# A change to a kernel

A Trainium2 kernel in raw Bass. Each change is traced through the code before it is run; then its result is given, and at the end why.

## The inputs

From the reference program:

~~~python
D_MODEL = 1024
BATCH = 1
SEQ = 512
DEPTH = 1
HEAD_DIM = 64
FOX_HEADS = 8
NSA_HEADS = 8
NSA_KV_GROUPS = 2
NSA_REP = NSA_HEADS // NSA_KV_GROUPS
CMP_BLOCK = 32
CMP_STRIDE = 16
CMP_HIDDEN = 256
SLC_BLOCK = 64
SLC_TOPK = 16
WINDOW = 512
Q_BLOCK = 128
REL_BUCKETS = 32
REL_MAX_DIST = 128
D_FF = 4 * D_MODEL
RMS_EPS = 1e-6
NEG_INF = -1e30
FORCED_SCORE = 1e4
SCALE = HEAD_DIM ** -0.5
FOX_W = FOX_HEADS * HEAD_DIM
NSA_W = NSA_HEADS * HEAD_DIM
KV_W = NSA_KV_GROUPS * HEAD_DIM
IN_SPLITS = (FOX_W, FOX_W, FOX_W, FOX_HEADS,
             NSA_W, KV_W, KV_W, KV_W, KV_W, KV_W, KV_W, 3 * NSA_HEADS,
             D_MODEL, D_MODEL)
IN_WIDTH = sum(IN_SPLITS)
GRID_W = 64
CTX_LEN = 256
N_HEADS = 8
N_KV_HEADS = 2
HEAD_DIM_2 = 128
ROPE_THETA = 10000.0
CONV_DIM = 512
CONV_WIDTH = 31
FFN_DIM = 2816
FFN_CONV_WIDTH = 3
EPS = 1e-6
Q_DIM = N_HEADS * HEAD_DIM_2
KV_DIM = N_KV_HEADS * HEAD_DIM_2
IN_DIM = Q_DIM + 2 * KV_DIM + 2 * CONV_DIM + 2 * D_MODEL
def setup_inputs(seed=0):
    out = dict(first_inputs(seed))
    for name, value in second_inputs(seed + 1).items():
        if name != "x":
            out[name + "_2"] = value
    return out
def setup_inputs(seed=0):
    import zlib
    import numpy as np
    out = dict(_drawn_inputs(seed))
    spreads = {}
    factors = {'g_attn': 3.253,
     'cmp_pe_k': 6.225,
     'ctx_2': 8.0,
     'c_ctx_2': 3.549,
     'b_mod_2': 2.823,
     'norm1_g_2': 8.0,
     'q_norm_g_2': 8.0,
     'k_norm_g_2': 8.0,
     'conv_dw_b_2': 22.118,
     'conv_ln_g_2': 34.257,
     'conv_ln_b_2': 33.24,
     'norm2_g_2': 8.0,
     'ffn_dw_b_2': 23.131,
     'final_g_2': 9.161}
    for name, (base, spread) in spreads.items():
        noise = np.random.default_rng([zlib.crc32(name.encode()), seed]).standard_normal(out[name].shape)
        drawn = base * np.exp(spread * noise) if base else spread * noise
        out[name] = __import__('jax').numpy.asarray(drawn.astype(out[name].dtype))
    for name, factor in factors.items():
        out[name] = (out[name] * factor).astype(out[name].dtype)
    return out
~~~

## The kernel

This version passes the check below. Parts that the changes do not touch are left out, as marked.

~~~python
from contextlib import ExitStack
import numpy as np
import concourse.bass as bass
from concourse import mybir
F32 = mybir.dt.float32
F32R = mybir.dt.float32r
ALU = mybir.AluOpType
ACT = mybir.ActivationFunctionType
AX = mybir.AxisListType.X
P = 128
T = 512
D = 1024
KT = D // P
NT = T // P
FOX_PAIRS = 4
# ... lines 16 to 19 left out
CW = 32
# ... lines 21 to 28 left out
FFN_T = 22
EPS = 1e-6
NEG = -1e30
S8 = 8.0
SC2 = 128.0 ** -0.5
RING = 4
AHEAD = 2
# ... lines 36 to 41 left out
V_AT, V_ALL = {}, 0
for _n, _w in V_SPEC:
    V_AT[_n] = V_ALL
    V_ALL += _w
GROUPS = [("fox_qk", 8), ("fox_v", 4), ("nsa_a", 4), ("mix", 16), ("gate", 16), ("branch", 8),
# ... lines 47 to 53 left out
BASE, PANELS = {}, 0
for _n, _w in GROUPS:
    BASE[_n] = PANELS
    PANELS += _w
COUNT = dict(GROUPS)
def build(nc, a, out):
# ... lines 60 to 63 left out
    def place(name, shape, dt, at=None):
        n = int(np.prod(shape[1:]))
        n = (n + 7) // 8 * 8
        if at is None:
            at = mark["at"]
            mark["at"] += n
        assert at + n <= room, (name, at, n, room)
        return nc.alloc_sbuf_tensor_at(name, list(shape), dt, offset=base0 + 4 * at)
    raw = place("raw", [P, RING, 8, P], F32)
    w_hi = place("w_hi", [P, RING, 8, P], F32R)
    w_lo = place("w_lo", [P, RING, 8, P], F32R, 0)
    h_hi = place("h_hi", [P, KT, T], F32R)
    h_lo = place("h_lo", [P, KT, T], F32R)
# ... lines 77 to 80 left out
    cst_r = place("cst_r", [P, 2 * P], F32R)
# ... lines 82 to 85 left out
    tmp_v = place("tmp_v", [P, 2, T], F32)
    tmp_s = place("tmp_s", [P, 2, T], F32)
    small_at = mark["at"]
    small = place("small", [P, 736], F32)
# ... lines 90 to 124 left out
    rs1 = place("rs1", [P, T], F32, tmp_at + 1536)
    sm = {"at": small_at}
    def sml(name, shape, dt=F32):
        t = place(name, shape, dt, sm["at"])
        sm["at"] += (int(np.prod(shape[1:])) + 7) // 8 * 8
        assert sm["at"] <= small_at + 632, (name, sm["at"] - small_at)
        return t
    vc_hi = place("vc_hi", [CW, P], F32R, cmp_at + 5120)
    vc_lo = place("vc_lo", [CW, P], F32R, cmp_at + 5248)
    kc_hi = sml("kc_hi", [P, CW], F32R)
    kc_lo = sml("kc_lo", [P, CW], F32R)
    gate_t = sml("gate_t", [P, NT, 24])
    c_q8 = sml("c_q8", [P, NT, 8])
# ... lines 138 to 140 left out
    factor = sml("factor", [P, 3, 4])
    factor2 = sml("factor2", [P, 3, 4])
    p_cmp = [sml("p_cmp0", [P, NT, CW]), sml("p_cmp1", [P, NT, CW]), place("p_cmp2", [P, NT, CW], F32, cmp_at + 5376)]
    hid_c = place("hid_c", [P, 2, 64], F32, cmp_at + 5504)
    tab = sml("tab", [32, 8])
    bf = sml("bf", [8, 1])
    silu_c = place("silu_c", [P, 16], F32, small_at + 632)
# ... lines 148 to 153 stand in the diff
    mod_x = place("mod_x", [P, 2 * D], F32, pool + 14336)
    wm = place("wm", [P, 2, 3 * D], F32, pool + 16384)
    x_ctx = place("x_ctx", [P, KT, CTX], F32, pool)
    q2_hi = place("q2_hi", [P, H2, T], F32R, pool)
    q2_lo = place("q2_lo", [P, H2, T], F32R, pool + 4096)
    k2_hi = place("k2_hi", [P, KV2, KEYS2], F32R, pool + 8192)
    k2_lo = place("k2_lo", [P, KV2, KEYS2], F32R, pool + 9728)
    v2_hi = place("v2_hi", [P, 6, KV2 * P], F32R, pool + 11264)
    v2_lo = place("v2_lo", [P, 6, KV2 * P], F32R, pool + 12800)
    hc_hi = place("hc_hi", [P, KT, CTX], F32R, pool + 14336)
    hc_lo = place("hc_lo", [P, KT, CTX], F32R, pool + 16384)
# ... lines 165 to 178 left out
    ps = nc.alloc_psum_tensor("ps", [P, 8, T], F32)
# ... lines 180 to 183 left out
    def sem(name):
        if name not in sems:
            sems[name] = nc.alloc_semaphore(name)
        return sems[name]
    landed = [sem(f"panel_landed_{s}") for s in range(RING)]
    hi_ready = sem("panel_hi_ready")
    lo_ready = sem("panel_lo_ready")
    used = sem("panel_used")
    bank_free = sem("bank_free")
# ... lines 193 to 200 left out
    def done(n):
        return n + 1 + RING
# ... lines 203 to 205 left out
    inst = [("fox", p, h, None) for p in range(FOX_PAIRS) for h in range(2)]
# ... lines 207 to 209 left out
    NI = len(inst)
    big_of, turn_of, first_turn, n_turn, n_big, n_small = [], [], [], 0, 0, 0
# ... lines 212 to 218 left out
    def pair_of(s):
        return inst[s][1] + (0 if inst[s][0] == "fox" else FOX_PAIRS)
    def head_of(s):
        return 2 * pair_of(s) + inst[s][2]
    def head_end(s):
        return s + 1 == NI or head_of(s + 1) != head_of(s)
# ... lines 225 to 228 left out
    def turns(s):
        return [0] if inst[s][0] == "cmp" else list(range(NT))
    def turned(s, j):
        return 0 <= s < NI and j in turns(s)
    SB_AT = [0, P, 3 * P, 6 * P]
    def scores_of(s, t):
        if inst[s][0] == "cmp":
            w = 8 * t + 7
# ... lines 237 to 244 stand in the diff
            if j in seen:
                pt_wait[first_turn[s] + j] = seen[j] + 1
            seen[j] = first_turn[s] + j
    UNITS, PAIRS = 2 * H2, KEYS2 // (2 * P)
    def s2(e):
        b = 2 * (1 - e)
        return ps[:, b:b + 2, :].rearrange("p b n -> p (b n)")
    block = ctx.enter_context(nc.Block())
    def loop(eng, group, body):
        last = BASE[group] + COUNT[group] == total
        n = COUNT[group] // RING - last
        if n == 1:
            for u in range(RING):
                body(0, u, True)
        elif n > 1:
            with eng.Fori(0, n) as i:
                for u in range(RING):
                    body(i, u, True)
        if last:
            for u in range(RING):
                body(n, u, u + AHEAD < RING)
    @block.sync
    def _(sp):
        sp.dma_start(vec[:], a["vectors"]).then_inc(in_v, 16)
        for f in range(4):
            sp.dma_start(X[:, 2 * f:2 * f + 2, :], a["x"][:, 2 * f:2 * f + 2, :]).then_inc(in_x[f], 16)
            if f == 0:
                sp.dma_start(raw[:, 0], a["panels"][0]).then_inc(landed[0], 16)
        sp.dma_start(cst[:, 0:C_EARLY], a["consts"][:, 0:C_EARLY]).then_inc(in_c, 16)
        for u in range(1, RING):
            sp.dma_start(raw[:, u], a["panels"][u]).then_inc(landed[u], 16)
        if total > RING:
            with sp.Fori(1, total // RING) as i:
                for u in range(RING):
                    sp.wait_ge(used, i * RING + (u + 1))
# ... lines 280 to 284 left out
        sp.wait_ge(sem("out_stored"), 16 * KT)
    @block.gpsimd
    def _(gp):
# ... lines 288 to 300 left out
        for n in range(16):
            if n == 8:
                gp.wait_ge(sem("rel_stored"), 16)
            if n >= 2:
# ... lines 305 to 307 left out
                else:
                    gp.wait_ge(sem("scored"), 4 * (8 + 3 * (m - 8) + 3))
# ... lines 310 to 315 left out
        gp.wait_ge(used, done(BASE["branch"] + 7))
        gp.dma_start(X[:], a["x"]).then_inc(sem("x_reloaded"), 16)
        for n in range(16):
            c, part, i = n // 4, n // 2 % 2, n % 2
            if n == 0:
                gp.wait_ge(used, done(BASE["out"] - 1))
# ... lines 322 to 327 left out
        gp.wait_ge(used, done(BASE["ff2_3"] + 7))
        gp.dma_start(x_ctx[:], a["ctx"]).then_inc(sem("ctx_loaded"), 16)
        gp.wait_ge(sem("ctx_loaded"), 16)
        for f in range(KT):
# ... lines 332 to 335 left out
            else:
                gp.wait_ge(sem("ctx_acc"), f)
                gp.tensor_tensor(c_acc[:], c_acc[:], c_sq[:, f % 2, :], ALU.add).then_inc(sem("ctx_acc"), 1)
        gp.wait_ge(sem("ctx_acc"), KT)
        gp.wait_ge(bank_free, BASE["kv2"] + 4 + 2)
        for f in range(CONV_T):
            for n, tap in enumerate(range(DVE_TAPS, TAPS)):
                x, w = u_pad[:, f, tap:tap + T], vcol("dw_w", f * TAPS + tap)
                if n == 0:
                    gp.tensor_scalar(conv[:, f, :], x, w, vcol("dw_b", f), ALU.mult, ALU.add).then_inc(sem("pool_tap"), 1)
                else:
# ... lines 347 to 349 left out
                    gp.tensor_tensor(conv[:, f, :], conv[:, f, :], conv_p[:], ALU.add).then_inc(sem("pool_tap"), 1)
    @block.scalar
    def _(act):
        step = {"n": 0}
        def split_hi(i, u, group):
            slot, turn = (u + AHEAD) % RING, (u + AHEAD) // RING
            act.wait_ge(landed[slot], (i + (BASE[group] // RING + turn + 1)) * 16)
            act.wait_ge(used, i * RING + (BASE[group] + u + AHEAD + 1))
            act.activation(w_hi[:, slot], raw[:, slot], ACT.Copy).then_inc(hi_ready, 1)
# ... lines 359 to 381 left out
        def panel_hi(n):
            act.wait_ge(landed[n % RING], 16 * (n // RING + 1))
            act.wait_ge(used, n + 1)
            act.activation(w_hi[:, n % RING], raw[:, n % RING], ACT.Copy).then_inc(hi_ready, 1)
        def hi_of_tmp(group, dst, total_f, part="_val"):
            def body(i, u, ahead):
                split_hi(i, u, group) if ahead else None
                act.wait_ge(sem(group + part), i * RING + (u + 1))
                act.activation(dst[:, bass.ds(i * RING + u, 1), :], tmp_v[:, u % 2:u % 2 + 1, :], ACT.Copy)\
                   .then_inc(sem(group + "_hi"), 1)
            loop(act, group, body)
        act.wait_ge(in_v, 16)
        for f in range(KT):
            act.wait_ge(in_x[f // 2], 16)
            act.activation(h_hi[:, f, :], X[:, f, :], ACT.Copy, scale=vcol("g_attn", f)).then_inc(n_hi, 1)
            act.wait_ge(n_acc, f - 1) if f > 1 else None
            act.activation(tmp_v[:, f % 2, :], X[:, f, :], ACT.Square).then_inc(n_sq, 1)
            if f in (2, 7):
                m = 0 if f == 2 else 1
                act.wait_ge(landed[m], 16)
                act.activation(w_hi[:, m], raw[:, m], ACT.Copy).then_inc(hi_ready, 1)
        act.wait_ge(in_c, 16)
        act.wait_ge(n_sum, 1)
        act.activation(rs1[:], ps[:, 4, :], ACT.Sqrt, scale=1.0 / D, bias=eps).then_inc(n_rms, 1)
        hi_of_tmp("fox_qk", q_hi, 8)
        act.activation(cst_r[:, 0:P], cst[:, C_ID:C_ID + P], ACT.Copy).then_inc(setup, 1)
        act.activation(cst_r[:, P:2 * P], cst[:, C_MASK:C_MASK + P], ACT.Copy).then_inc(setup, 1)
        def v_out(t_sem, at, views):
# ... lines 410 to 416 left out
        for m in range(4):
# ... lines 418 to 423 left out
            if m == 1:
                act.wait_ge(sem("gate_n_val"), 1)
                act.activation(sig_n[:], tmp_v[0:24, 0, :], ACT.Sigmoid).then_inc(sem("gate_n"), 1)
            if m in (2, 3):
                act.wait_ge(sem("blk_ready"), m - 1)
                act.activation(blk_hi[m - 2], blk_f[:], ACT.Copy).then_inc(sem("blk_hi_done"), 1)
        def cmp_sums(kv):
            act.wait_ge(used, done(BASE["mix"] + 8 * kv + 7))
            act.activation(hsum[:, kv, :], ps[:, 2 + kv, 0:256], ACT.Copy).then_inc(sem("cmp_sums"), 1)
# ... lines 433 to 437 left out
        for n in range(16):
            panel_hi(BASE["mix"] + n + AHEAD)
            if n in (0, 2):
                act.wait_ge(sem("kn_val"), n // 2 + 1)
                act.activation(kn_hi[:, n // 2, :], tmp_v[:, n // 2, :], ACT.Copy).then_inc(sem("kn_hi_done"), 1)
# ... lines 443 to 446 left out
            if n >= 8 and n % 2 == 0:
                k = n // 2 - 4
                act.wait_ge(sem("nsa_q_val"), k + 1)
                act.activation(nq_hi[:, k, :], tmp_v[:, k % 2, :], ACT.Copy).then_inc(sem("nsa_q_hi"), 1)
# ... lines 451 to 459 left out
        def fox_bias(s):
            act.wait_ge(sem(f"bias_loaded_{s % 2}"), 16 * (s // 2 + 1))
            if s >= 3:
                act.wait_ge(sem("turned"), first_turn[s - 3] + NT)
# ... lines 464 to 467 left out
        def exp(s, t):
# ... lines 469 to 472 left out
            buf, w = scores_of(s, t)
            act.activation(buf, buf, ACT.Exp, bias=neg_max[:, s % 3, t:t + 1],
                           accum_out=row_sum[:, s % 3, t:t + 1]).then_inc(sem("exp_done"), 1)
        def hi_turn(s, j):
# ... lines 477 to 480 left out
            if r in pt_wait:
                act.wait_ge(sem("pv_done"), pt_wait[r])
            rows, at, w = pt_shape(s, j)
            act.activation(pt_hi[0:rows, at:at + w], ps[0:rows, 4 + r % 2, 0:w], ACT.Copy).then_inc(sem("pt_hi_done"), 1)
        def o_hi(s):
            p, half = pair_of(s), inst[s][2]
            r = slice(64 * half, 64 * half + 64)
            act.wait_ge(sem("pv_done"), first_turn[s] + len(turns(s)))
            dst = q_hi[r, p, :] if p < FOX_PAIRS else nq_hi[r, p - FOX_PAIRS, :]
            act.activation(dst, ps[r, 6 + half, :], ACT.Copy).then_inc(sem("o_hi_done"), 1)
# ... lines 491 to 495 left out
        act.activation(vc_hi[:], ps[0:CW, 7, P:2 * P], ACT.Copy).then_inc(sem("vc_hi_done"), 1)
        for s in range(NI + 3):
            exp(s - 1, 0)
            exp(s - 1, 1)
            hi_turn(s - 2, 0)
            exp(s - 1, 2)
            exp(s - 1, 3)
# ... lines 503 to 520 stand in the diff
        for c in range(4):
            g = f"ff1_{c}"
            def body(i, u, ahead):
                split_hi(i, u, g) if ahead else None
                act.wait_ge(used, i * RING + done(BASE[g] + u))
                act.activation(tmp_s[:, u % 2, :], ps[:, u % 2, :], ACT.Relu).then_inc(sem("relu_done"), 1)
                act.wait_ge(sem("relu_squared"), i * RING + (8 * c + u + 1))
                act.activation(f_hi[:, bass.ds(i * RING + u, 1), :], tmp_v[:, u % 2:u % 2 + 1, :], ACT.Copy)\
                   .then_inc(sem("f_hi_done"), 1)
            loop(act, g, body)
            only_split(f"ff2_{c}")
        norm("final1", X, T, None, None)
        norm("norm2", X, T, h_hi, 0)
        act.wait_ge(sem("ctx_sum"), 1)
        act.activation(c_rstd[:], ps[:, 5, :CTX], ACT.Sqrt, scale=1.0 / D, bias=eps).then_inc(sem("ctx_rms"), 1)
        def glu(i, u, ahead):
            split_hi(i, u, "glu") if ahead else None
            act.wait_ge(used, i * RING + done(BASE["glu"] + u))
            if u % 2:
                act.activation(tmp_s[:, u // 2, :], ps[:, 1, :], ACT.Sigmoid).then_inc(sem("glu_sig"), 1)
            act.wait_ge(sem("ctx_val"), i * RING + (u + 1))
            act.activation(hc_hi[:, bass.ds(i * RING + u, 1), :], tmp_v[:, u % 2:u % 2 + 1, :CTX], ACT.Identity,
                           bias=mod[:, bass.ds(i * RING + (48 + u), 1)]).then_inc(sem("ctx_hi"), 1)
        loop(act, "glu", glu)
        def k_squares(u):
            act.wait_ge(used, done(BASE["kv2"] + u))
            for m, (bank, N) in enumerate([(u, T), (2 + u, CTX)]):
                act.activation(tmp_s[:, m, :N], ps[:, bank, :N], ACT.Square).then_inc(sem("h_sq"), 1)
                act.activation(kg[:, m, :N], ps[:, bank, :N], ACT.Copy, scale=vcol("k_g")).then_inc(sem("h_gained"), 1)
            act.wait_ge(sem("h_gained"), 2 * u + 2)
            act.sem_inc(bank_free, 1)
        def k_tail(u):
            act.wait_ge(sem("h_aux"), u + 1)
            act.activation(rstd[:], ps[:, 4, :], ACT.Sqrt, scale=1.0 / P, bias=eps).then_inc(sem("h_rms"), 1)
            act.activation(sq_acc[:, :CTX], ps[:, 6, :CTX], ACT.Sqrt, scale=1.0 / P, bias=eps).then_inc(sem("h_rms"), 1)
            for m, (dst, N) in enumerate([(k2_hi[:, u, CTX:KEYS2], T), (k2_hi[:, u, 0:CTX], CTX)]):
                act.wait_ge(sem("h_val"), 2 * u + m + 1)
                act.activation(dst, tmp_v[:, m, :N], ACT.Copy).then_inc(sem("h_hi_done"), 1)
        def v_hi2(g):
            act.wait_ge(sem("v2_turned"), 2 * g + 1)
            act.activation(v2_hi[:, 2:6, g * P:(g + 1) * P], ps[:, 4 + 2 * g, :].rearrange("p (t n) -> p t n", n=P),
                           ACT.Copy).then_inc(sem("v2_hi_done"), 1)
            act.wait_ge(sem("v2_turned"), 2 * g + 2)
            act.activation(v2_hi[:, 0:2, g * P:(g + 1) * P], ps[:, 5 + 2 * g, 0:CTX].rearrange("p (t n) -> p t n", n=P),
                           ACT.Copy).then_inc(sem("v2_hi_done"), 1)
# ... lines 566 to 575 left out
        def q2_squares(m):
            act.wait_ge(used, done(BASE["q2"] + m))
            act.activation(tmp_s[:, m % 2, :], ps[:, m % 2, :], ACT.Square).then_inc(sem("q_sq"), 1)
            act.activation(qg[:, m % 2, :], ps[:, m % 2, :], ACT.Copy, scale=vcol("q_g")).then_inc(sem("q_gained"), 1)
            act.wait_ge(sem("q_gained"), m + 1)
            act.sem_inc(bank_free, 1)
        def q2_tail(m):
# ... lines 583 to 585 left out
            act.activation(q2_hi[:, m, :], tmp_v[:, 0, :], ACT.Copy).then_inc(sem("q_hi_done"), 1)
# ... lines 587 to 600 left out
        def hi_turn2(w, j):
            if 0 <= w < UNITS:
# ... lines 603 to 606 left out
                act.activation(pt2_hi[:, r % 2, :], ps[:, 4 + r % 2, :], ACT.Copy).then_inc(sem("pt2_hi_done"), 1)
        def o2_hi(h):
            act.wait_ge(sem("pv2_done"), 2 * PAIRS * (h + 1))
            act.activation(q2_hi[:, h, :], ps[:, 6 + h % 2, :], ACT.Copy).then_inc(sem("o2_hi_done"), 1)
# ... lines 611 to 619 left out
        def gate2(i, u, ahead):
            split_hi(i, u, "gate2") if ahead else None
            act.wait_ge(used, i * RING + done(BASE["gate2"] + u))
# ... lines 623 to 649 left out
        at = 0
        for c in range(3):
            g = f"up_{c}"
            def up(i, u, ahead):
# ... lines 654 to 656 left out
                if u % 2 == 0:
                    act.activation(tmp_s[:, b, :], ps[:, 0, :], ACT.Identity,
                                   scale=vec[:, bass.ds(f + (V_AT["ffn_w"] + FFN_T), 1)],
# ... lines 660 to 670 left out
    def _(dve):
# ... lines 672 to 676 left out
        def split_lo(i, u, group):
            slot = (u + AHEAD) % RING
            dve.wait_ge(hi_ready, i * RING + (BASE[group] + u + AHEAD + 1))
            dve.tensor_tensor(w_lo[:, slot], raw[:, slot], w_hi[:, slot].bitcast(F32), ALU.subtract).then_inc(lo_ready, 1)
# ... lines 681 to 737 left out
        def panel_lo(n):
            dve.wait_ge(hi_ready, n + 1)
            dve.tensor_tensor(w_lo[:, n % RING], raw[:, n % RING], w_hi[:, n % RING].bitcast(F32), ALU.subtract)\
               .then_inc(lo_ready, 1)
        dve.sem_inc(used, RING)
# ... lines 743 to 745 left out
        dve.memset(blk_f[:].rearrange("p j (g c) -> p (j g) c", c=CW)[:, :, NCB:CW], 0.0).then_inc(setup, 1)
        dve.wait_ge(in_v, 16)
        for f in range(KT):
            dve.wait_ge(n_hi, f + 1)
            dve.scalar_tensor_tensor(h_lo[:, f, :], X[:, f, :], vcol("g_attn", f), h_hi[:, f, :].bitcast(F32),
                                     ALU.mult, ALU.subtract).then_inc(n_lo, 1)
# ... lines 752 to 754 left out
            else:
                dve.wait_ge(n_acc, f)
                dve.tensor_tensor(sq_acc[:], sq_acc[:], tmp_v[:, f % 2, :], ALU.add).then_inc(n_acc, 1)
            if f in (2, 7):
                m = 0 if f == 2 else 1
                dve.wait_ge(hi_ready, m + 1)
                dve.tensor_tensor(w_lo[:, m], raw[:, m], w_hi[:, m].bitcast(F32), ALU.subtract).then_inc(lo_ready, 1)
# ... lines 762 to 764 left out
        def v_copy(j, group, m):
            dve.wait_ge(used, done(BASE[group] + m))
            if j >= 2:
                dve.wait_ge(sem("v_turned"), j - 1)
            dve.tensor_tensor(tmp_v[:, j % 2, :], ps[:, m % 2, :], rs1[:], ALU.mult).then_inc(bank_free, 1)
# ... lines 770 to 779 left out
        for m in range(4):
            panel_lo(BASE["nsa_a"] + m + AHEAD)
            dve.wait_ge(used, done(BASE["nsa_a"] + m))
            if m == 0:
                dve.tensor_tensor(zf[:], ps[0:8, 0, :], rs1[0:8, :], ALU.mult).then_inc(bank_free, 1)
                dve.wait_ge(bank_free, BASE["nsa_a"] + 1 + 2)
                dve.tensor_scalar(zf[:], zf[:], bf[:, 0:1], None, ALU.add).then_inc(sem("forget_z"), 1)
# ... lines 787 to 791 left out
                dve.tensor_tensor_scan(cum[:], lf_a[:], zf[:], 0.0, ALU.mult, ALU.add).then_inc(sem("c_summed"), 1)
            if m == 1:
                dve.tensor_tensor(tmp_v[0:24, 0, :], ps[0:24, 1, :], rs1[0:24, :], ALU.mult).then_inc(sem("gate_n_val"), 1)
# ... lines 795 to 816 left out
        for n in range(16):
# ... lines 818 to 825 left out
            if n % 2 == 0:
                dve.wait_ge(used, done(BASE["mix"] + n))
            if n in (0, 2):
                k = n // 2
                dve.tensor_tensor(tmp_v[:, k, :], ps[:, k, :], rs1[:], ALU.mult).then_inc(sem("kn_val"), 1)
# ... lines 831 to 833 left out
            if n in (4, 6):
                j = n // 2 + 2
                dve.tensor_tensor(tmp_v[:, j % 2, :], ps[:, j % 2, :], rs1[:], ALU.mult).then_inc(bank_free, 1)
            if n in (6, 8):
                v_out(n // 2 + 1, v_dst(vn_hi, n // 2 + 1), v_dst(vn_lo, n // 2 + 1))
            if n >= 8 and n % 2 == 0:
                k = n // 2 - 4
                dve.wait_ge(sem("v_turned"), min(k, 1) + 5)
                dve.tensor_tensor(tmp_v[:, k % 2, :], ps[:, k % 2, :], rs1[:], ALU.mult).then_inc(sem("nsa_q_val"), 1)
                dve.wait_ge(sem("nsa_q_hi"), k + 1)
                dve.tensor_tensor(nq_lo[:, k, :], tmp_v[:, k % 2, :], nq_hi[:, k, :].bitcast(F32), ALU.subtract)\
                   .then_inc(bank_free, 1)
            if n == 15:
                dve.wait_ge(sem("kc_hi_done"), 2)
                for g in range(2):
                    dve.tensor_tensor(kc_lo[64 * g:64 * g + 64, :], ps[64 * g:64 * g + 64, 6, P + CW * g:P + CW * g + CW],
                                      kc_hi[64 * g:64 * g + 64, :].bitcast(F32), ALU.subtract).then_inc(sem("kc_lo_done"), 1)
            if n % 2:
                dve.wait_ge(bank_free, BASE["mix"] + n + 2)
                dve.sem_inc(bank_free, 1)
        dve.wait_ge(sem("gate_t_ready"), 1)
        dve.wait_ge(sem("vc_hi_done"), 1)
        dve.tensor_tensor(vc_lo[:], ps[0:CW, 7, P:2 * P], vc_hi[:].bitcast(F32), ALU.subtract).then_inc(sem("vc_lo_done"), 1)
        def score_room(s):
            kind = inst[s][0]
            if kind == "fox":
                dve.wait_ge(sem("fox_bias"), NT * (s + 1))
            else:
                n = load_of(s)
                dve.wait_ge(sem(f"bias_loaded_{n % 2}"), 16 * (n // 2 + 1))
                prev = [r for r in range(s) if (inst[r][0] == "cmp") == (kind == "cmp")]
                if len(prev) >= 3:
                    dve.wait_ge(sem("turned"), first_turn[prev[-3]] + len(turns(prev[-3])))
        def score(s, t):
            if s >= NI:
                return
            if t == 0:
# ... lines 871 to 877 stand in the diff
                c0 = T - P - t * P + CMP_BLOCK - 1
# ... lines 879 to 885 stand in the diff
                dve.wait_ge(sem("scored"), NT * (s + 1))
                dve.tensor_scalar(neg_max[:, s % 3, :], row_max[:, s % 3, :], -1.0, None, ALU.mult)\
                   .then_inc(sem("neg_max_ready"), 1)
        def normalize(s):
            if not 0 <= s < NI:
                return
            kind, p, half, b = inst[s]
            dve.wait_ge(sem("exp_done"), NT * (s + 1))
            f = factor[:, s % 3, :]
            chain(dve.reciprocal(f, row_sum[:, s % 3, :]))
            if b is not None:
# ... lines 897 to 900 left out
                if kind == "cmp":
                    chain(dve.tensor_tensor(f[:, 0:1], f[:, 0:1], cst[:, C_ROW:C_ROW + 1], ALU.mult))
            for t in range(NT):
                buf, w = scores_of(s, t)
                last = dve.tensor_scalar(buf, buf, f[:, t:t + 1], None, ALU.mult)
            last.then_inc(sem("normed"), 1)
        def lo_turn(s, j):
            if not turned(s, j):
                return
            rows, at, w = pt_shape(s, j)
            r = first_turn[s] + j
            dve.wait_ge(sem("pt_hi_done"), r + 1)
            dve.tensor_tensor(pt_lo[0:rows, at:at + w], ps[0:rows, 4 + r % 2, 0:w],
                              pt_hi[0:rows, at:at + w].bitcast(F32), ALU.subtract).then_inc(sem("pt_lo_done"), 1)
        def o_lo(s):
            p, half = pair_of(s), inst[s][2]
            r = slice(64 * half, 64 * half + 64)
            hi, lo = (q_hi, q_lo) if p < FOX_PAIRS else (nq_hi, nq_lo)
# ... lines 919 to 956 stand in the diff
                split_lo(i, u, group) if ahead else None
                dve.wait_ge(used, i * RING + done(BASE[group] + u))
                x = X[:, bass.ds(i * RING + u, 1), :]
                if gain is None:
                    dve.tensor_tensor(x, ps[:, u % 2:u % 2 + 1, :], x, ALU.add).then_inc(bank_free, 1)
                else:
                    dve.scalar_tensor_tensor(x, ps[:, u % 2:u % 2 + 1, :], mod[:, bass.ds(i * RING + (gain + u), 1)], x,
                                             ALU.mult, ALU.add).then_inc(bank_free, 1)
            loop(dve, group, body)
# ... lines 966 to 968 left out
        norm("norm_mlp", X, T, h_hi, h_lo, gain_of("g_mlp"), None)
# ... lines 970 to 986 left out
        for c in range(4):
# ... lines 988 to 1000 left out
            def ff2(i, u, ahead):
                split_lo(i, u, g2) if ahead else None
                mod_sums(c, 1, i, u)
                dve.wait_ge(used, i * RING + done(BASE[g2] + u))
                x = X[:, bass.ds(i * RING + u, 1), :]
                dve.tensor_tensor(x, ps[:, u % 2:u % 2 + 1, :], x, ALU.add).then_inc(bank_free, 1)
# ... lines 1007 to 1027 left out
        def glu(i, u, ahead):
# ... lines 1029 to 1039 left out
            dve.scalar_tensor_tensor(hc_lo[:, bass.ds(n, 1), :], tmp_v[:, u % 2:u % 2 + 1, :CTX], mod[:, bass.ds(n + 48, 1)],
                                     hc_hi[:, bass.ds(n, 1), :].bitcast(F32), ALU.add, ALU.subtract).then_inc(sem("ctx_lo"), 1)
# ... lines 1042 to 1061 left out
        def v_copy2(g):
            dve.wait_ge(used, done(BASE["kv2"] + 2 + g))
# ... lines 1064 to 1234 left out
    def _(pe):
        ident, ones = cst[:, C_ID:C_ID + P], cst[:, C_ONE:C_ONE + P]
        def panel(i, u, group, out, blocks, hi, lo, N=T, ready=None, last=True, first=True, free=None):
            if first:
                pe.wait_ge(lo_ready, i * RING + (BASE[group] + u + 1))
# ... lines 1240 to 1247 left out
            if last:
                ins.then_inc(used, 1)
        ALL = [(k, k) for k in range(KT)]
        def panels(group, ready=None, hi=h_hi, lo=h_lo, blocks=ALL):
            loop(pe, group, lambda i, u, ahead: panel(i, u, group, ps[:, u % 2, :], blocks, hi, lo, ready=ready))
# ... lines 1253 to 1259 left out
        for m in range(8):
            i, u = divmod(m, RING)
            panel(i, u, "fox_qk", ps[:, u % 2, :], ALL, h_hi, h_lo, ready=lambda k: (n_lo, k + 1))
            if m == 0:
                pe.wait_ge(in_c, 16)
                pe.wait_ge(n_acc, KT)
# ... lines 1266 to 1293 left out
        def compress(n):
            kv, c = divmod(n // 2, 4)
            pe.wait_ge(lo_ready, BASE["mix"] + n + 1)
# ... lines 1297 to 1302 left out
            ins.then_inc(used, 1)
        def fold(kv):
            pe.wait_ge(in_c2, 16)
            pe.wait_ge(sem("cmp_sums"), kv + 1)
            for f in range(2):
                ins = pe.matmul(ps[:, 6 + kv, 64 * f:64 * f + 64], hsum[:, kv, f * P:(f + 1) * P], cst[:, C_FOLD:C_FOLD + 64],
                                start=True, stop=True)
            ins.then_inc(sem("cmp_folded"), 1)
# ... lines 1311 to 1318 left out
        for n in range(16):
# ... lines 1320 to 1331 left out
            if n == 10:
                fold(0)
# ... lines 1334 to 1339 left out
        def keys_of(s):
            kind, p, half, b = inst[s]
            r = slice(64 * half, 64 * half + 64)
            if kind == "fox":
                return q_hi[r, p, :], q_lo[r, p, :], q_hi[r, 4 + p, :], q_lo[r, 4 + p, :]
            if kind == "cmp":
                return nq_hi[r, p, :], nq_lo[r, p, :], kc_hi[r, :], kc_lo[r, :]
            n = 0 if kind == "slc" else 1
            return nq_hi[r, p, :], nq_lo[r, p, :], kn_hi[r, n, :], kn_lo[r, n, :]
        def qk(s, t):
            if s >= NI:
# ... lines 1351 to 1366 stand in the diff
            if not turned(s, j):
                return
            if j == 0:
                pe.wait_ge(sem("normed"), s + 1)
            r = first_turn[s] + j
            if r >= 2:
                pe.wait_ge(sem("pt_lo_done"), r - 1)
            if inst[s][0] == "cmp":
                for t in range(NT):
                    ins = pe.transpose(ps[0:CW, 4 + r % 2, t * P:(t + 1) * P], p_cmp[big_of[s]][:, t, :], ident)
            else:
                for t in range(j, NT):
# ... lines 1379 to 1381 left out
        def pv(s, j):
            if not turned(s, j):
                return
            kind, p, half, b = inst[s]
            r = first_turn[s] + j
            rows, at, w = pt_shape(s, j)
            if kind == "fox":
                vh, vl = v_hi[:, j, p * P:(p + 1) * P], v_lo[:, j, p * P:(p + 1) * P]
            elif kind == "cmp":
                vh, vl = vc_hi[:], vc_lo[:]
            else:
                n = 0 if kind == "slc" else 1
                vh, vl = vn_hi[:, n, j], vn_lo[:, n, j]
            out = ps[:, 6 + half, T - w:T]
            begin = head_start(s) and j == 0
            end = head_end(s) and j == turns(s)[-1]
            if begin and head_of(s) >= 2:
                pe.wait_ge(sem("o_done"), head_of(s) - 1)
            pe.wait_ge(sem("pt_lo_done"), r + 1)
            pe.matmul(out, vh, pt_hi[0:rows, at:at + w], start=begin, stop=False, skip_group_check=True)
# ... lines 1402 to 1407 stand in the diff
        for s in range(NI + 2):
            if s == 1:
                fold(1)
                pe.wait_ge(sem("cmp_hidden"), 2)
                for g in range(2):
                    for f in range(2):
                        ins = pe.matmul(ps[0:CW, 7, P + 64 * g:P + 64 * g + 64], hid_c[:, f, CW * g:CW * g + CW], w2v[:, f, :],
                                        start=f == 0, stop=f == 1)
                ins.then_inc(sem("cmp_v_out"), 1)
            if s == 2:
# ... lines 1418 to 1435 stand in the diff
            panel(i, u, "branch", ps[:, b, :], [(k, k) for k in range(4)], q_hi, q_lo, last=False)
            panel(i, u, "branch", ps[:, b + 1, :], [(4 + k, k) for k in range(4)], nq_hi, nq_lo, first=False)
        loop(pe, "branch", branch)
        panels("out", evacuated("branch"))
        column_sum("norm_mlp", T)
        for c in range(4):
            panels(f"ff1_{c}", normed("norm_mlp"))
            panels(f"ff2_{c}", evacuated(f"ff1_{c}"), f_hi, f_lo)
# ... lines 1444 to 1449 left out
        pe.wait_ge(sem("ctx_acc"), KT)
# ... lines 1451 to 1455 left out
        pe.wait_ge(sem("ctx_lo"), KT + 1)
# ... lines 1457 to 1574 left out
def host_layout(i):
# ... lines 1576 to 1585 left out
    cut = np.cumsum([512, 512, 512, 8, 512, 128, 128, 128, 128, 128, 128, 24, D, D])[:-1]
# ... lines 1587 to 1589 left out
    cmp = [g[n][0].reshape(4, 4, P, 2, P).transpose(0, 2, 1, 3, 4).reshape(4, P, 8, P) for n in ("cmp_w1_k", "cmp_w1_v")]
# ... lines 1591 to 1593 left out
            .reshape(16, P, KT, P), "gate": tiles(np.concatenate([ga, gb], 1)),
            "branch": np.concatenate([tiles(g["w_br_fox"][0], 4), tiles(br_n, 4)], 2), "out": tiles(g["w_out"][0])}
# ... lines 1596 to 1606 left out
    up, down, at = g["w_up_2"][0], g["w_down_2"][0], 0
# ... lines 1608 to 1615 left out
    panels = np.concatenate([part[n] for n, _ in GROUPS])
# ... lines 1617 to 1675 left out
~~~

## The check

Each version is built for the chip and then run in the instruction-level simulator with its race detector on. The run must end, and the outputs must be finite and agree with the reference within bounds. A version can fail by a data race, a semaphore race, a deadlock, NaN or inf, wrong values, a read of memory that it has not written, or a refusal by the build. The simulator fills memory that was never written with NaN and refuses most reads of bytes that still belong to an earlier tile.

## Change 1, to the kernel above

~~~diff
--- before.py
+++ after.py
@@ -148,6 +148,11 @@
     mod = place("mod", [P, 64], F32, small_at + 648)
     gains = place("gains", [P, 24], F32, small_at + 712)
     gates = place("gates", [P, 16, T], F32, pool + 8192)
+    GATE_AT = [pool + 12288]
+    for _p in range(FOX_PAIRS):
+        GATE_AT += [pool + (4 + _p) * T, pool + 4096 + (4 + _p) * T]
+    GATE_AT += [pool + 8192 + T * _n for _n in range(7)]
+    gate_z = [place(f"gate_z{g}", [P, T], F32, at) for g, at in enumerate(GATE_AT)]
     f_hi = place("f_hi", [P, 8, T], F32R, pool)
     f_lo = place("f_lo", [P, 8, T], F32R, pool + 4096)
     mod_a = place("mod_a", [P, 6 * D], F32, pool + 8192)
@@ -237,8 +242,41 @@
             return p_cmp[big_of[s]][:, t, 0:w], w
         w = (t + 1) * P
         return sb[big_of[s]][:, SB_AT[t]:SB_AT[t] + w], w
+    def score_ps(s, t, w):
+        if inst[s][0] == "cmp":
+            return ps[:, 2, 256 + CW * t:256 + CW * t + w]
+        bank, at = ((1, 3 * P), (2, 0), (1, 0), (0, 0))[t]
+        return ps[:, bank, at:at + w]
     def pt_shape(s, j):
         return (CW, 0, T) if inst[s][0] == "cmp" else (P, PT_AT[j], T - j * P)
+    def kind_of(s):
+        return inst[s][0] if 0 <= s < NI else None
+    def is_big(s):
+        return kind_of(s) in ("fox", "slc", "win")
+    def gate_slots(s):
+        if s < 2:
+            return (0, 1, 2, 3, 4, 5)
+        if s >= NI:
+            return (0, 2, 3, 5) if is_big(s - 2) else (0, 2)
+        if is_big(s) and is_big(s - 2):
+            return (0, 1, 2, 3, 5)
+        return (0, 2, 3, 5) if is_big(s - 2) else (0, 1, 2)
+    GATE_FILL, GATE_ENDS, _at, _skip = {}, {}, 0, False
+    for s in range(NI + 2):
+        for n in gate_slots(s):
+            if _skip:
+                _skip = False
+            elif _at < 16 * KT:
+                GATE_FILL[s, n] = divmod(_at, KT)
+                _at += 1
+                if _at % KT == 0:
+                    GATE_ENDS[s, n], _skip = _at // KT - 1, True
+    for _at in range(_at, 16 * KT):
+        GATE_FILL[NI + 2, _at] = divmod(_at, KT)
+        if _at % KT == KT - 1:
+            GATE_ENDS[NI + 2, _at] = _at // KT
+    def gates_ended(s):
+        return [g for (r, n), g in sorted(GATE_ENDS.items()) if r == s]
     pt_wait, seen = {}, {}
     for s in range(NI):
         for j in turns(s):
@@ -503,18 +541,25 @@
             hi_turn(s - 2, 1)
             hi_turn(s - 2, 2)
             hi_turn(s - 2, 3)
+            for g in gates_ended(s):
+                panel_hi(BASE["gate"] + g + AHEAD)
             if s >= 3 and head_end(s - 3):
                 o_hi(s - 3)
             if s + 1 < FOX_PAIRS * 2:
                 fox_bias(s + 1)
-        act.wait_ge(bank_free, BASE["gate"] + 2)
-        def gate1(i, u, ahead):
-            split_hi(i, u, "gate") if ahead else None
-            act.wait_ge(sem("gate_val"), i * RING + (u + 1))
-            act.activation(gates[:, bass.ds(i * RING + u, 1), :], tmp_v[:, u % 2:u % 2 + 1, :], ACT.Sigmoid)\
-               .then_inc(bank_free, 1)
-        loop(act, "gate", gate1)
-        hi_of_tmp("branch", h_hi, 8)
+        def gate_sigmoid(f):
+            for n, g in ((2 * f + 1, f), (2 * f + 2, f + 8)):
+                act.wait_ge(bank_free, BASE["gate"] + g + 1 + 2)
+                act.activation(gate_z[g][:], gate_z[g][:], ACT.Sigmoid).then_inc(sem("gate_sig"), 1)
+        for g in gates_ended(NI + 2):
+            panel_hi(BASE["gate"] + g + AHEAD)
+        gate_sigmoid(0)
+        for m in range(8):
+            panel_hi(BASE["branch"] + m + AHEAD)
+            if m + 1 < 8:
+                gate_sigmoid(m + 1)
+            act.wait_ge(sem("branch_val"), m + 1)
+            act.activation(h_hi[:, m, :], tmp_v[:, m % 2, :], ACT.Copy).then_inc(sem("branch_hi"), 1)
         only_split("out")
         act.activation(silu_c[:, :], vec[:, V_AT["c"]:V_AT["c"] + 16], ACT.Silu).then_inc(sem("silu_c_ready"), 1)
         norm("norm_mlp", X, T, h_hi, None)
@@ -871,7 +916,7 @@
                 score_room(s)
             kind = inst[s][0]
             buf, w = scores_of(s, t)
-            dve.wait_ge(sem("qk_done"), NT * s + t + 1)
+            dve.wait_ge(sem("qk_done"), NT * (s + 1) if kind == "cmp" else NT * s + t + 1)
             if kind == "fox":
                 add = buf
             elif kind == "cmp":
@@ -879,7 +924,7 @@
                 add = bias[:, load_of(s) % 2, c0:c0 + CMP_STRIDE * (w - 1) + 1:CMP_STRIDE]
             else:
                 add = bias[:, load_of(s) % 2, T - w:T]
-            dve.tensor_tensor_reduce(out=buf, in0=ps[:, t, 0:w], in1=add, scale=1.0 / S8, scalar=-3e38,
+            dve.tensor_tensor_reduce(out=buf, in0=score_ps(s, t, w), in1=add, scale=1.0 / S8, scalar=-3e38,
                                      op0=ALU.add, op1=ALU.max, accum_out=row_max[:, s % 3, t:t + 1])\
                .then_inc(sem("scored"), 1)
             if t == NT - 1:
@@ -919,38 +964,52 @@
             dve.wait_ge(sem("o_hi_done"), head_of(s) + 1)
             dve.tensor_tensor(lo[r, p % 4, :], ps[r, 6 + half, :], hi[r, p % 4, :].bitcast(F32), ALU.subtract)\
                .then_inc(sem("o_done"), 1)
+        def gate_out(g):
+            dve.wait_ge(used, done(BASE["gate"] + g))
+            if 1 <= g < 9:
+                dve.wait_ge(sem("qk_done"), NT * (2 * ((g - 1) // 2) + 2))
+            elif g >= 9:
+                dve.wait_ge(sem("pv_done"), first_turn[2 * FOX_PAIRS])
+            dve.tensor_tensor(gate_z[g][:], ps[:, 3, :], rs1[:], ALU.mult).then_inc(bank_free, 1)
+        def gate_at(s, *slots):
+            for n in slots:
+                if (s, n) in GATE_ENDS:
+                    gate_out(GATE_ENDS[s, n])
         for s in range(NI + 3):
             score(s, 0)
             score(s, 1)
             lo_turn(s - 2, 0)
+            gate_at(s, 0)
             score(s, 2)
             score(s, 3)
+            gate_at(s, 1)
             lo_turn(s - 2, 1)
+            gate_at(s, 2)
             lo_turn(s - 2, 2)
+            gate_at(s, 3)
             lo_turn(s - 2, 3)
+            if s < NI + 2:
+                gate_at(s, 4, 5)
             normalize(s - 1)
+            for g in gates_ended(s) if s < NI + 2 else []:
+                panel_lo(BASE["gate"] + g + AHEAD)
             if s >= 3 and head_end(s - 3):
                 o_lo(s - 3)
-        def gate1(i, u, ahead):
-            split_lo(i, u, "gate") if ahead else None
-            dve.wait_ge(used, i * RING + done(BASE["gate"] + u))
-            dve.tensor_tensor(tmp_v[:, u % 2, :], ps[:, u % 2, :], rs1[:], ALU.mult).then_inc(sem("gate_val"), 1)
-        loop(dve, "gate", gate1)
+        for g in gates_ended(NI + 2):
+            panel_lo(BASE["gate"] + g + AHEAD)
+            gate_out(g)
         dve.wait_ge(bank_free, BASE["branch"] + 2)
-        def branch(i, u, ahead):
-            split_lo(i, u, "branch") if ahead else None
-            b = 2 * (u % 2)
-            f = i * RING + u
-            dve.wait_ge(used, i * RING + done(BASE["branch"] + u))
-            dve.tensor_tensor(tmp_s[:, 0:1, :], ps[:, b:b + 1, :], gates[:, bass.ds(f, 1), :], ALU.mult)
-            dve.tensor_tensor(tmp_s[:, 1:2, :], ps[:, b + 1:b + 2, :], gates[:, bass.ds(f + 8, 1), :], ALU.mult)\
-               .then_inc(sem("branch_gated"), 1)
-            dve.wait_ge(sem("branch_gated"), f + 1)
-            dve.tensor_tensor(tmp_v[:, u % 2, :], tmp_s[:, 0, :], tmp_s[:, 1, :], ALU.add).then_inc(sem("branch_val"), 1)
-            dve.wait_ge(sem("branch_hi"), f + 1)
-            dve.tensor_tensor(h_lo[:, bass.ds(f, 1), :], tmp_v[:, u % 2:u % 2 + 1, :], h_hi[:, bass.ds(f, 1), :].bitcast(F32),
-                              ALU.subtract).then_inc(bank_free, 1)
-        loop(dve, "branch", branch)
+        for m in range(8):
+            panel_lo(BASE["branch"] + m + AHEAD)
+            b = 2 * (m % 2)
+            dve.wait_ge(used, done(BASE["branch"] + m))
+            dve.wait_ge(sem("gate_sig"), 2 * m + 2)
+            dve.tensor_tensor(tmp_s[:, 0, :], ps[:, b, :], gate_z[m][:], ALU.mult)
+            dve.tensor_tensor(tmp_s[:, 1, :], ps[:, b + 1, :], gate_z[m + 8][:], ALU.mult).then_inc(sem("branch_gated"), 1)
+            dve.wait_ge(sem("branch_gated"), m + 1)
+            dve.tensor_tensor(tmp_v[:, m % 2, :], tmp_s[:, 0, :], tmp_s[:, 1, :], ALU.add).then_inc(sem("branch_val"), 1)
+            dve.wait_ge(sem("branch_hi"), m + 1)
+            dve.tensor_tensor(h_lo[:, m, :], tmp_v[:, m % 2, :], h_hi[:, m, :].bitcast(F32), ALU.subtract).then_inc(bank_free, 1)
         dve.wait_ge(sem("x_reloaded"), 16)
         def add_to_x(group, gain=None):
             def body(i, u, ahead):
@@ -1351,16 +1410,22 @@
                 return
             qh, ql, kh, kl = keys_of(s)
             fox = inst[s][0] == "fox"
-            if s:
-                pe.wait_ge(sem("scored"), NT * (s - 1) + t + 1)
-            w = 8 * t + 8 if inst[s][0] == "cmp" else (t + 1) * P
-            out = ps[:, t, 0:w]
+            small = inst[s][0] == "cmp"
+            before = s - 1 if is_big(s - 1) or small else s - 2
+            if small and t == 0:
+                pe.wait_ge(sem("scored"), NT * (s - 1) + 2)
+            elif not small and t == 2:
+                pe.wait_ge(sem("scored"), NT * s + 1)
+            elif not small and before >= 0:
+                pe.wait_ge(sem("scored"), NT * s if t == 1 and before < s - 1 else NT * before + (3, 2, 0, 4)[t])
+            w = 8 * t + 8 if small else (t + 1) * P
+            out = score_ps(s, t, w)
             c = slice(t * P, (t + 1) * P)
             pe.matmul(out, qh[:, c], kh[:, 0:w], start=True, stop=False, skip_group_check=True)
             pe.matmul(out, qh[:, c], kl[:, 0:w], start=False, stop=False, skip_group_check=True)
             ins = pe.matmul(out, ql[:, c], kh[:, 0:w], start=False, stop=not fox, skip_group_check=True)
             if fox:
-                ins = pe.matmul(ps[:, t, w - P:w], cst_r[:, 0:P], cst_r[:, P:2 * P], start=False, stop=True,
+                ins = pe.matmul(out[:, w - P:w], cst_r[:, 0:P], cst_r[:, P:2 * P], start=False, stop=True,
                                 skip_group_check=True)
             ins.then_inc(sem("qk_done"), 1)
         def turn_p(s, j):
@@ -1402,6 +1467,20 @@
             pe.matmul(out, vh, pt_lo[0:rows, at:at + w], start=False, stop=False, skip_group_check=True)
             pe.matmul(out, vl, pt_hi[0:rows, at:at + w], start=False, stop=end, skip_group_check=True)\
               .then_inc(sem("pv_done"), 1)
+        def gate_fill(s, slot):
+            if (s, slot) not in GATE_FILL:
+                return
+            g, k = GATE_FILL[s, slot]
+            n = BASE["gate"] + g
+            if k == 0:
+                pe.wait_ge(lo_ready, n + 1)
+                pe.wait_ge(bank_free, n + 2)
+            hi, lo = w_hi[:, n % RING, k, :], w_lo[:, n % RING, k, :]
+            pe.matmul(ps[:, 3, :], hi, h_hi[:, k, :], start=k == 0, stop=False, skip_group_check=True)
+            pe.matmul(ps[:, 3, :], hi, h_lo[:, k, :], start=False, stop=False, skip_group_check=True)
+            ins = pe.matmul(ps[:, 3, :], lo, h_hi[:, k, :], start=False, stop=k == KT - 1, skip_group_check=True)
+            if k == KT - 1:
+                ins.then_inc(used, 1)
         pe.wait_ge(setup, 3)
         pe.wait_ge(sem("cmp_sums"), 2)
         pe.wait_ge(bank_free, BASE["mix"] + 16 + 2)
@@ -1418,18 +1497,25 @@
                 pe.wait_ge(sem("vc_lo_done"), 1)
             qk(s, 0)
             qk(s, 1)
+            gate_fill(s, 0)
             turn_p(s - 2, 0)
             qk(s, 2)
+            gate_fill(s, 1)
             qk(s, 3)
             turn_p(s - 2, 1)
+            gate_fill(s, 2)
             pv(s - 2, 0)
             turn_p(s - 2, 2)
+            gate_fill(s, 3)
             pv(s - 2, 1)
             turn_p(s - 2, 3)
+            gate_fill(s, 4)
             pv(s - 2, 2)
+            gate_fill(s, 5)
             pv(s - 2, 3)
+        for n in range(16 * KT):
+            gate_fill(NI + 2, n)
         pe.wait_ge(sem("o_done"), 16)
-        panels("gate")
         pe.wait_ge(bank_free, BASE["branch"] + 2)
         def branch(i, u, ahead):
             b = 2 * (u % 2)
~~~

### Trace

1. Hunks in order.
 - Placement adds `gate_z[0..15]`: `pool + 12288`, then `pool + (4+p)*512` and `pool + 4096 + (4+p)*512`, then `pool + 8192 + 512*n`.
 - Helpers add `score_ps` (banks 0 to 2), `gate_slots`, `GATE_FILL` and `GATE_ENDS`.
 - ACT: `panel_hi` goes into the attention loop; `gate_sigmoid` works in place; the branch loop is unrolled.
 - DVE: cmp `qk_done` wait, `score_ps` read, `gate_out`, unrolled branch.
 - PE: new `scored` waits in `qk`, `gate_fill` into bank 3, `panels("gate")` removed.

2. Score banks. For a big instance t=0 is bank 1 columns 384..511, t=1 bank 2 columns 0..255, t=2 bank 1 columns 0..383, t=3 bank 0. Cmp uses bank 2 from 256+32t, widths 8 to 32, ending at 384. No columns overlap inside an instance, and each output stays in one bank.

3. Can PE write a bank that DVE is reading? The PSUM page of the Trainium skill calls that a collision even at disjoint columns.
 - s=0: t=2 waits `scored` 1, so the t=0 read of bank 1 has ended.
 - s=1, before=0: t=0 waits 3 (t=2 read), t=1 waits 2, t=2 waits 5, t=3 waits 4. Each covers the last reader of its bank.
 - s=8 (cmp): t=0 waits 4*7+2=30, the bank 2 read of s=7. Later t need nothing provided DVE does not read early; DVE waits `NT * (s + 1)` = 36 first.
 - s=9: before=7. t=0 waits 31, t=1 waits `NT * s` = 36 (all cmp reads), t=2 waits 37, t=3 waits 32.
 - s=10: before=9, the plain form.
 All pairs are closed.

4. Accumulation bits. Could t=2's `start=True` clear the bits of t=0 in bank 1? It clears bits, not data, and t=0's group has stopped and been scored. Cmp groups in bank 2 run one after another to `stop`. The fox mask goes to `out[:, w - P:w]`, inside its own open group. Bank 3 carries only the gate group over its interleaved slots.

5. Slot table by hand. The printed bias wait `4 * (8 + 3 * (m - 8) + 3)` fits eight fox instances followed by triples; with the triple read as cmp, slc, win, NI=32. s=0 gives k=0..5 and s=1 slots 0,1 give k=6,7, so `GATE_ENDS[1,1]`=0; slot (1,2) is skipped. Gate 1 takes (1,3),(1,4),(1,5), then (2,0),(2,1),(2,2),(2,3),(2,5). Slot (3,0) is skipped, and gate 2 runs from (3,1) to (4,3). Gate 3 ends at (6,2), gate 4 at (8,2). Capacity: 6+6+30 for fox, 8*(4+5+3)=96, then 4+4, total 146. The need is 128 plus 15 skips between gates, 143. All gates end inside the loop, so the NI+2 leftovers are empty and ACT's s=NI+2 trip adds no second `panel_hi`.

6. Does a gate start lack its panel? Gate n needs `lo_ready` n+1. Gates 0 and 1 come from the mix loop's `+ AHEAD`. Gate g+2 is split at the end of the iteration where gate g ended; gate g+2 begins at least nine slots later, and no iteration has more than six. Gate 2's split is in iteration 1, its start is (3,1). Gate 15 splits branch 1, and the branch loop covers branch 2 to out 1, which leaves the AHEAD lead for `only_split("out")`.

7. Can waits close a cycle? PE at k=0 waits `bank_free` n+2, that is gate n-1 evacuated. End at (1,1), next at (1,3): DVE's `gate_at(s, 1)` comes after `score(s, 3)`, whose `qk(s, 3)` PE issues before slot 3. End at (6,2), next at (6,5): `gate_at(s, 2)` needs only PE work issued earlier. End at (2,5), next (3,1): `gate_at(s, 4, 5)` precedes `normalize`. For cmp, DVE now waits for `qk(s,3)` before `score(s,0)`; PE meanwhile passes `turn_p(s-2,0)`, needing `normed` and `pt_lo_done` of earlier iterations. Slot 1 is absent for cmp, and a slot 0 start needs only an evacuation from iteration s-1.

8. DVE's `panel_lo` waits for ACT's `panel_hi`, which follows `hi_turn(s - 2, 3)`. That needs PE's fourth turn, and DVE did the earlier `lo_turn`s already. `panel_hi` needs `used` of gate g-2, long done, and its DMA. No cycle.

9. Who else uses the bytes of `gate_z`? For g=1..8 the offsets match K tiles 4+p of `q_hi` and `q_lo`, if those start at pool and pool+4096; their placement is left out, though the old `gates` at pool+8192 leaves exactly that room. `gate_out(3)` waits `qk_done` 4*(2*1+2)=16, both heads of pair 1; gate 1 waits 8 at iteration 2. Branch reads only tiles 0..3 of `q_hi`, `q_lo`. For g=9..15 the wait `pv_done` at `first_turn[8]` ends every fox PV, fitting V in that range; that placement is also unprinted.

10. `gate_z[0]` at pool+12288 waits only for gate 0's `used`. What lives there during attention is left out. One tile of fitting size is `hsum`, 512 words; its last read, `fold(1)`, is issued by PE at the head of s=1, before gate 0's final matmul at (1,1), and matmuls complete in order. This is a fit, not proof; a live `kn_hi` there would spoil values.

11. Initial bank 3: the last reader is ACT's `hsum` copy of `ps[:, 3, 0:256]`, and PE waits `cmp_sums` 2 plus `BASE["mix"] + 16 + 2` before the loop.

12. Tail. `bank_free` gets sixteen increments, now all from DVE, so `BASE["branch"] + 2` holds as before. ACT sigmoid order is 0,8,1,9,..., and DVE waits `gate_sig` 2m+2, exactly gates m and m+8. `tmp_s` of trip m follows `branch_hi` m, whose chain passes the previous add's completion. `h_hi` is overwritten only after `branch_val`, after every gate matmul. `gate_val` has no waiter left. PE's first branch write to banks 0 to 3 follows `o_done` 16 and all evacuations. All operands stay legal: DVE takes one PSUM input, ACT works on SBUF.

13. Weighing. Bank rules, counts, slot ends and waits all closed. The riskiest new access is `gate_out`'s write over old pool bytes; for g=1..8 the `qk_done` wait closes it, for g≥9 the `pv_done` wait. The unseen tenant of pool+12288 is the remaining doubt, with a race or wrong values as its form. The forecast is a pass.

Verdict before the run: it passes the check (chance of passing: 82 in 100).

### Result

The version deadlocked.

~~~text
DeadlockException: Deadlock detected!
simulate(): machine quiescent with 41 timeline(s) still parked — deadlock:
  core 0 I-14028: parked on SemWait { wait: SyncWait { sync_type: semaphore, id: 106, ant_name: Some("panel_used"), wait_mode: sem_ge_reg, wait_value: None, wait_reg: Some("SP_tmp_177") }, receive_overhead_ns: 0 }
  core 0 I-248: parked on SemWait { wait: SyncWait { sync_type: semaphore, id: 137, ant_name: Some("fox_bias"), wait_mode: sem_ge_imm, wait_value: Some(8), wait_reg: None }, receive_overhead_ns: 8 }
  core 0 I-3412: parked on SemWait { wait: SyncWait { sync_type: semaphore, id: 168, ant_name: Some("vc_hi_done"), wait_mode: sem_ge_imm, wait_value: Some(1), wait_reg: None }, receive_overhead_ns: 7 }
  core 0 I-683: parked on SemWait { wait: SyncWait { sync_type: semaphore, id: 162, ant_name: Some("cmp_folded"), wait_mode: sem_ge_imm, wait_value: Some(2), wait_reg: None }, receive_overhead_ns: 4 }
  core 0 I-8074: parked on SemWait { wait: SyncWait { sync_type: semaphore, id: 138, ant_name: Some("scored"), wait_mode: sem_ge_imm, wait_value: Some(1), wait_reg: None }, receive_overhead_ns: 29 }
[cut]
~~~

## Trying a fix

PE is parked on `scored` 1: at s=0, t=2 the change's `pe.wait_ge(sem("scored"), NT * s + 1)` asks for one score. DVE cannot give it, for before its score loop it waits for `vc_hi_done` 1. ACT's `vc_hi` copy comes after its wait for `cmp_folded` 2, likely in the left-out lines just before it. The second increment comes from `fold(1)`, which PE issues only under `if s == 1:`, behind `qk(0, 2)`. The older `if s:` guard made every s=0 score matmul free of waits. The `panel_used` and `fox_bias` waits follow; the message is cut. PE must issue `fold(1)` and the `cmp_v_out` matmuls before any wait on `scored`. The new wait protects bank 1, so the block moves to s=0 instead.

~~~diff
--- before.py
+++ after.py
@@ -1486,5 +1486,5 @@
         pe.wait_ge(bank_free, BASE["mix"] + 16 + 2)
         for s in range(NI + 2):
-            if s == 1:
+            if s == 0:
                 fold(1)
                 pe.wait_ge(sem("cmp_hidden"), 2)
~~~

`fold(1)` and the `cmp_v_out` matmuls now precede `qk(0, 2)`, so ACT can write `vc_hi` and DVE can reach `score(0, 0)`. Formerly nothing in trip 0 made PE wait, so the move drops no ordering that bank 7 or `hsum` had. Counts and space stay the same. The `vc_lo_done` wait at s=2 still guards PV. Open risks are the tenant of pool+12288 under `gate_z[0]` and anything the early deadlock hid in later trips. Chance of passing: 80 in 100.

The patched version passed the check.

The run confirms that trip 0 now completes; it was not run on a chip. The patch cures the fault but orders more than needed: `qk(0, 0)` and `qk(0, 1)` now also follow `cmp_hidden` 2, though neither waits on `scored`. "PE must issue" is too strong: DVE's `vc_hi_done` wait and the `vc_lo` subtraction could move behind the scores of s=0 instead, provided that ACT makes its first `fox_bias` call, in left-out lines, before its wait for `cmp_folded` 2. That was not run. That ACT's `cmp_folded` wait stands before the `vc_hi` copy was a guess at left-out lines. The cycle follows without it: the copy reads `ps[0:CW, 7, P:2 * P]`, which PE first writes in the block under `if s == 1:`, so ACT, in the version that passed, must wait for that block before the copy.

## Why change 1 failed

The rule is that a wait may ask only for work that the awaited engine can reach without anything the waiting engine issues later. Before change 1, `if s:` kept the `scored` waits out of s=0, so PE ran on to s=1 whatever DVE was waiting for.

The rule comes from the code and the runs. A chip would hang too: the Trainium skill's hang page names unsatisfiable semaphore waits as a usual cause (not run).

The trace in hindsight. Step 3 holds for bank order, but it prepared the miss. It wrote "s=0: t=2 waits `scored` 1, so the t=0 read of bank 1 has ended" and used the wait as protection, without asking whether DVE can reach that read while PE stands still. Step 7 asked "Can waits close a cycle?" but traced only gate evacuations and the cmp wait, never s=0; that is where the trace went wrong. Step 13's "waits all closed" was therefore false.

The removed `if s:` stood in the diff, and DVE's wait ahead of `def score_room` in the printed code. Step 10 even placed `fold(1)` "at the head of s=1", without setting it against the s=0 wait.

The slot counts of step 5 (146 slots, 143 needed) recount correctly, as do the wait values of step 3; they were checked for capacity and bank order, not for progress. The doubt about `pool + 12288` named no fault: the patched version keeps that placement and passes.

To carry over. When a change adds a wait, above all to the first trip of a loop that had none there, follow the awaited engine up to the awaited work, its code before its own loop included. Check that nothing it waits for, directly or through another engine, is issued by the waiting engine after the new wait.
